# A change to a kernel

A Trainium2 kernel in Tile for eight cores. Each change is traced through the code before it is run; then its result is given, and at the end why.

## The inputs

From the reference program:

~~~python
D_MODEL = 2048
BATCH = 1
SEQ = 512
DEPTH = 1
HEAD_DIM = 128
ROPE_THETA = 10000.0
BLOCK = 128
A_PATTERNS = ((128, 1), (512, 4), (2048, 16))
A_HEADS_PER_GROUP = 4
A_GROUPS = len(A_PATTERNS)
A_HEADS = A_HEADS_PER_GROUP * A_GROUPS
A_QKV = A_HEADS * HEAD_DIM
A_OUT = A_HEADS_PER_GROUP * HEAD_DIM
B_Q_HEADS = 8
B_KV_HEADS = 2
B_GROUP = B_Q_HEADS // B_KV_HEADS
B_WINDOW = 128
B_Q = B_Q_HEADS * HEAD_DIM
B_KV = B_KV_HEADS * HEAD_DIM
IN_COLS = 3 * A_QKV + B_Q + 2 * B_KV + 2 * D_MODEL
PEER_HEADS = 8
PEER_QDIM = 256
PEER_HALF = PEER_QDIM // 2
N_KEYS = 128
N_EXPERTS = N_KEYS * N_KEYS
PEER_TOPK = 16
PEER_CHUNK = 128
PLE_DIM = 256
LN_EPS = 1e-5
DN_ALPHA = (2 * DEPTH) ** 0.25
DN_BETA = (8 * DEPTH) ** -0.25
kernel_name = "hybrid_dilated_swa_peer_deepnorm"
_drawn_inputs = setup_float32
def setup_float32(seed: int = 0) -> dict:
    key = jax.random.key(0)
    ks = jax.random.split(key, 18)
    f = jnp.float32
    def nrm(k, shape, scale):
        return jax.random.normal(k, shape, f) * scale
    return {
        "x": nrm(ks[0], (BATCH, SEQ, D_MODEL), 1.0),
        "p": nrm(ks[1], (DEPTH, BATCH, SEQ, PLE_DIM), 1.0),
        "w_in": nrm(ks[2], (DEPTH, D_MODEL, IN_COLS), D_MODEL ** -0.5),
        "sinks": nrm(ks[3], (DEPTH, B_Q_HEADS), 0.5),
        "w_branch_a": nrm(ks[4], (DEPTH, A_OUT, D_MODEL), A_OUT ** -0.5),
        "w_branch_b": nrm(ks[5], (DEPTH, B_Q, D_MODEL), B_Q ** -0.5),
        "w_out": nrm(ks[6], (DEPTH, D_MODEL, D_MODEL), DN_BETA * D_MODEL ** -0.5),
        "ln1_g": 1.0 + nrm(ks[7], (DEPTH, D_MODEL), 0.02),
        "ln1_b": nrm(ks[8], (DEPTH, D_MODEL), 0.02),
        "peer_wq": nrm(ks[9], (DEPTH, D_MODEL, PEER_HEADS * PEER_QDIM), D_MODEL ** -0.5),
        "peer_subkeys": nrm(ks[10], (DEPTH, PEER_HEADS, 2, N_KEYS, PEER_HALF), PEER_HALF ** -0.5),
        "peer_u": nrm(ks[11], (DEPTH, N_EXPERTS, D_MODEL), D_MODEL ** -0.5),
        "peer_v": nrm(ks[12], (DEPTH, N_EXPERTS, D_MODEL), DN_BETA * PEER_HEADS ** -0.5),
        "ple_gate": nrm(ks[13], (DEPTH, D_MODEL, D_MODEL), D_MODEL ** -0.5),
        "ple_proj": nrm(ks[14], (DEPTH, PLE_DIM, D_MODEL), DN_BETA * PLE_DIM ** -0.5),
        "ln2_g": 1.0 + nrm(ks[15], (DEPTH, D_MODEL), 0.02),
        "ln2_b": nrm(ks[16], (DEPTH, D_MODEL), 0.02),
    }
def setup_float32(seed=0):
    import zlib
    import numpy as np
    out = dict(_drawn_inputs(seed))
    spreads = {}
    factors = {'sinks': 8.0, 'ln2_g': 2.748, 'ln2_b': 2.901}
    for name, (base, spread) in spreads.items():
        noise = np.random.default_rng([zlib.crc32(name.encode()), seed]).standard_normal(out[name].shape)
        drawn = base * np.exp(spread * noise) if base else spread * noise
        out[name] = __import__('jax').numpy.asarray(drawn.astype(out[name].dtype))
    for name, factor in factors.items():
        out[name] = (out[name] * factor).astype(out[name].dtype)
    return out
def setup_inputs():
    return {k: jnp.asarray(v).astype(jnp.bfloat16) for k, v in setup_float32(0).items()}
~~~

## The kernel

This version passes the check below. Parts that the changes do not touch are left out, as marked.

~~~python
import numpy as np
import concourse.bass as bass
import concourse.tile as tile
from concourse import mybir
from concourse.kernels.custom_comms import mesh
BF = mybir.dt.bfloat16
F32 = mybir.dt.float32
U32 = mybir.dt.uint32
ALU = mybir.AluOpType
ACTF = mybir.ActivationFunctionType
AX = mybir.AxisListType
RG = [list(range(8))]
ALPHA = float(2.0 ** 0.25)
SCALE = float(128.0 ** -0.5)
# ... lines 15 to 29 left out
def _tables():
# ... lines 31 to 51 left out
    ident = np.eye(128, dtype=np.float32)
# ... lines 53 to 59 left out
def kernel(tc, ins, outs):
# ... lines 61 to 74 left out
    kvh = pid // 4
    x_d = ins["x"][0]
    w_d = ins["w_in"][0]
    with ExitStack() as es:
        cst = es.enter_context(tc.tile_pool(name="cst", bufs=1))
        blk = es.enter_context(tc.tile_pool(name="blk", bufs=22))
        b8 = es.enter_context(tc.tile_pool(name="b8", bufs=6))
        wk = es.enter_context(tc.tile_pool(name="wk", bufs=2))
        dr = es.enter_context(tc.tile_pool(name="dr", bufs=1, space=bass.MemoryType.DRAM))
        ps = es.enter_context(tc.tile_pool(name="ps", bufs=2, space=bass.MemoryType.PSUM))
        flip = [0]
        def evac(out, in_, scale=None, act=False):
            flip[0] += 1
            if act or flip[0] % 2:
                if scale is None:
                    nc.scalar.copy(out, in_)
                else:
                    nc.scalar.mul(out, in_, scale)
            else:
                if scale is None:
                    nc.vector.tensor_copy(out, in_)
                else:
                    nc.vector.tensor_scalar(out, in_, scale, None, ALU.mult)
        def mm():
            return ps.tile([128, 512], F32, name="mm", tag="mm", bufs=4)
        def aux():
            return ps.tile([128, 512], F32, name="aux", tag="aux", bufs=2)
        def auxt():
            return ps.tile([128, 8, 128], BF, name="auxt", tag="aux", bufs=2)
        def utr():
            return ps.tile([128, 8, 128], BF, name="utr", tag="utr", bufs=2)
# ... lines 106 to 109 left out
        def sm2(shape, dt, name):
            return wk.tile(shape, dt, name=name, tag="t2", bufs=6)
# ... lines 112 to 119 left out
        with tc.manual_schedule(engines={mybir.EngineType.PE}):
            clock = [0.0]
            later = []
            def after(delay, cost, fn):
                later.append((clock[0] + delay, len(later), cost, fn))
            def due(limit):
                while True:
                    ready = [e for e in later if e is not None and e[0] <= limit]
                    if not ready:
                        return
                    e = min(ready, key=lambda z: (z[0], z[1]))
                    later[e[1]] = None
                    clock[0] = max(clock[0], e[0]) + e[2]
                    e[3]()
            def pe(cost, fn, arrive=0.0):
                due(max(clock[0], arrive))
# ... lines 136 to 141 stand in the diff
            def fill():
                while any(e is not None for e in later):
                    nxt = min(e[0] for e in later if e is not None)
                    if nxt <= clock[0] or not fillers:
                        due(max(nxt, clock[0]))
                    else:
                        cost, fn = fillers.pop(0)
                        fn()
                        clock[0] += cost
            def pairs(ap):
                return ap.bitcast(F32)
            cc = cst.tile([128, 512], BF, name="cc")
            nc.scalar.dma_start(out=cc[:], in_=c_d[:, :])
            ident, swap, ones, iota = (cc[:, i * 128:(i + 1) * 128] for i in range(4))
            xr, wqd = [], []
            v = w_d[:, bass.ds(pid * 512, 512)].rearrange("(k p) c -> p k c", p=128)
            def load_quad(h):
                t = b4([128, 4, 512], BF, "wqd")
                nc.sync.dma_start(out=t[:], in_=v[:, h * 4:(h + 1) * 4, :])
                wqd.append(t)
            for tb in range(4):
                t = b4([128, 2048], BF, "xr")
                nc.sync.dma_start(out=t[:], in_=x_d[tb * 128:(tb + 1) * 128, :])
                xr.append(t)
# ... lines 166 to 169 left out
            def load_mat(col):
                t = b4([128, 16, 128], BF, "wm")
                nc.sync.dma_start(out=t[:], in_=w_d[:, bass.ds(col, 128)].rearrange("(k p) c -> p k c", p=128))
                return t
            def load_rows(dram, src=None):
                res = []
                v = dram.rearrange("(a c i s) n -> a i c s n", a=4, c=8, s=2)
                for h in range(2):
                    t = b4([128, 8, 256], BF, "wrows")
                    if src is not None:
                        hold(t[0:1, 0, 0:1], src)
                    for a in range(4):
                        nc.sync.dma_start(out=t[a * 32:(a + 1) * 32].rearrange("p (c s) n -> p c s n", s=2), in_=v[a][:, h * 4:(h + 1) * 4])
                    res.append(t)
                return lambda k, c: res[k // 8][:, k % 8, c * 128:(c + 1) * 128]
            def load_pair(dram, src=None):
                res = []
                v = dram.rearrange("(k p) c -> p k c", p=128)
                for h in range(2):
                    t = b4([128, 8, 256], BF, "wpair")
                    if src is not None:
                        hold(t[0:1, 0, 0:1], src)
                    nc.sync.dma_start(out=t[:], in_=v[:, h * 8:(h + 1) * 8, :])
                    res.append(t)
                return lambda k, c: res[k // 8][:, k % 8, c * 128:(c + 1) * 128]
            w_sn = load_mat(4096 + pid * 128 + kvh * 1024)
            load_quad(3)
            rp = b4([128, 2, 1024], BF, "rp")
            nc.sync.dma_start(out=rp[:, :, 0:512], in_=rope_d[:, :, :].rearrange("a p t -> p a t"))
            nc.sync.dma_start(out=rp[:, :, 512:768], in_=rope_d[:, :, bass.ds(par * 256, 256)].rearrange("a p t -> p a t"))
            nc.sync.dma_start(out=rp[:, :, 768:1024], in_=rope_d[:, :, bass.ds(256 - par * 256, 256)].rearrange("a p t -> p a t"))
            w_qB = load_mat(4608 + pid * 128)
            mb = cst.tile([128, 256], BF, name="mb")
            nc.sync.dma_start(out=mb[:], in_=mb_d[:, :])
            snk_b = cst.tile([128, 1], BF, name="snk_b")
# ... lines 205 to 211 stand in the diff
                nc.sync.dma_start(out=xo[a * 32:(a + 1) * 32], in_=xv[bass.ds(pid % 4, 1), bass.ds(kvh, 1), a].rearrange("q e j b f -> (q e j) b f"))
            gw = [load_pair(w_d[:, bass.ds(6144 + n * 2048 + pid * 256, 256)]) for n in range(2)]
            xT = [t8([128, 8, 512], BF, "xT") for _ in range(2)]
            def x_block(tb):
                for h in range(2):
                    t = utr() if h else auxt()
                    for k in range(8):
                        nc.tensor.transpose(t[:, k, :], xr[tb][:, (h * 8 + k) * 128:(h * 8 + k + 1) * 128], ident)
                    ov = xT[h][:].rearrange("p k (a m) -> p k a m", a=2)[:, :, :, tb * 64:(tb + 1) * 64]
                    evac(ov, t[:].rearrange("p k (m a) -> p k a m", a=2))
            def xall(k):
                return xT[k // 8][:, k % 8, :]
            uts, urs, wqs, after_norm = [], [], [], []
            hT = [None, None]
            def u_fetch(src=None):
                if len(urs) < 16 and (len(urs) < 4 or after_norm):
                    ec = len(urs)
                    if src is None and 4 <= ec < 8:
                        src = after_norm[0]
                    ur = b4([128, 4, 512], BF, "ur")
                    if src is not None:
                        hold(ur[0:1, 0, 0:1], src)
                    v = ins["peer_u"][0][ec * 128:(ec + 1) * 128, :].rearrange("(b j) (a f) -> a j b f", b=4, a=4)
                    for a in range(4):
                        nc.sync.dma_start(out=ur[a * 32:(a + 1) * 32], in_=v[a])
                    urs.append(ur)
            def u_load():
                ec = len(uts)
# ... lines 240 to 245 stand in the diff
                for c in range(0, 8, 2):
                    nc.vector.transpose(dst[:, c:c + 2], src[:, c:c + 2])
                u_fetch()
            wo = []
            lnt = b4([128, 512], BF, "lnt")
            nc.gpsimd.memset(lnt[:], 0.0)
            for n, nm in enumerate(("ln1_g", "ln1_b")):
                for a in range(4):
                    nc.sync.dma_start(out=lnt[a * 32 + n:a * 32 + n + 1, :], in_=ins[nm][0:1, a * 512:(a + 1) * 512])
            lng = cst.tile([8, 2, 256], BF, name="lng")
            for n, nm in enumerate(("ln2_g", "ln2_b")):
                nc.sync.dma_start(out=lng[:, n, :], in_=ins[nm][0].rearrange("(d f) -> d f", d=8))
            eps = cst.tile([128, 1], F32, name="eps")
            nc.gpsimd.memset(eps[:], 1e-5)
            sel = cst.tile([8, 128], BF, name="sel")
            nc.sync.dma_start(out=sel[:], in_=sel_d[:, :])
            tok = cst.tile([128, 128], F32, name="tok")
            nc.sync.dma_start(out=tok[:], in_=tok_d[:, :])
            wba = b4([128, 4, 256], BF, "wba")
            nc.sync.dma_start(out=wba[:], in_=ins["w_branch_a"][0].rearrange("(k p) c -> p k c", p=128))
            wbb = b4([128, 8, 256], BF, "wbb")
            nc.sync.dma_start(out=wbb[:], in_=ins["w_branch_b"][0].rearrange("(k p) c -> p k c", p=128))
            for k in range(2):
                t = b4([128, 2048], BF, "wo")
                nc.sync.dma_start(out=t[:], in_=ins["w_out"][0][k * 128:(k + 1) * 128, :])
                wo.append(t)
            wop = []
            def permute_wo():
                for k in range(2):
                    t = b4([128, 16, 128], BF, "wop")
                    for e in range(2):
                        nc.gpsimd.tensor_scalar(t[:].rearrange("p (c s) (a i) -> p s c a i", s=2, a=4)[:, e],
                                                wo[k][:].rearrange("p (a c i s) -> p s c a i", a=4, c=8, s=2)[:, e], 0.5, None, ALU.mult)
                    wop.append(t)
            wbr = [wba, wbb]
            zs = t8([128, 8, 512], BF, "zs")
            zr = t8([128, 8, 512], BF, "zr")
# ... lines 283 to 287 left out
            def quad_first(tb):
                for j in range(4):
                    if tb == 0:
                        quads[j] = mm()
                    for k in range(4):
                        nc.tensor.matmul(quad_cols(quads[j][:], tb), wqd[0][:, k, j * 128:(j + 1) * 128], quad_cols(xall(k), tb), start=tb == 0 and k == 0, stop=False)
            def quad(j, part):
                q = quads[j]
                for k in range(part * 4, part * 4 + 4):
                    nc.tensor.matmul(q[:], wqd[k // 4][:, k % 4, j * 128:(j + 1) * 128], xall(k), start=False, stop=k == 15)
                if part < 3:
                    return
                nc.scalar.copy(zs[:, 2 * j, :], q[:])
                nc.vector.tensor_copy(zs[:, 2 * j + 1, 0:256], q[:, 256:512])
                nc.vector.tensor_copy(zs[:, 2 * j + 1, 256:512], q[:, 0:256])
            def single(w, dst, q):
                def part(p):
                    for k in range(p * 4, p * 4 + 4):
                        nc.tensor.matmul(q[:], w[:, k, :], xall(k), start=k == 0, stop=k == 15)
                    if p == 3:
                        nc.scalar.copy(dst, q[:])
                for p in range(4):
                    pe(1.05, lambda: part(p))
            zq = cst.tile([128, 512], BF, name="zq")
# ... lines 312 to 316 left out
            def quad_parts(part):
                for j in range(4):
                    pe(1.05, lambda: quad(j, part))
            quad_parts(1)
            quad_parts(2)
            def blocks(ap):
# ... lines 323 to 350 stand in the diff
            vB = cst.tile([128, 4, 128], BF, name="vB")
            qAt = cst.tile([128, 768], BF, name="qAt")
            kA0 = cst.tile([128, 512], BF, name="kA0")
            kA12 = cst.tile([128, 512], BF, name="kA12")
            vA0 = cst.tile([128, 4, 128], BF, name="vA0")
# ... lines 356 to 390 stand in the diff
                n = len(pieces)
# ... lines 392 to 397 stand in the diff
                    for m in range(c0, m1):
                        nc.tensor.matmul(s[:, (m - c0) * 128:(m - c0 + 1) * 128], pieces[m][0], pieces[m][1], start=True, stop=True)
                    last = m1 == n
# ... lines 401 to 434 stand in the diff
            orB = t8([128, 8, 512], BF, "orB")
            ob_v = osB[:].rearrange("p (a m) -> p a m", a=2)
            left = [4, 2]
            def done_b():
# ... lines 439 to 444 stand in the diff
                    ag(orA[:], osA[:])
                    after(3.0, 0.0, lambda: None)
            def attend_b(b):
                pcs = [(nat(qB, b), nat(kB, kb), vB[:, kb, :]) for kb in ((b - 1, b) if b else (0,))]
                attend("b", pcs, mb[:, (0 if b else 128):256], snk[:, 0:1], ob_v[:, :, b * 64:(b + 1) * 64],
                       done_b)
            def attend_a(u):
                sl = slice(u * 128, (u + 1) * 128)
                pcs = [(qAt[:, sl], nat(kA0, kb), vA0[:, kb, :]) for kb in ((1, 2, 3) if u else (0, 1))]
                for g in (1, 2):
                    for kb in range(u + 1):
                        qo, ko = g * 256, (g - 1) * 256
# ... lines 457 to 481 stand in the diff
            sg = b4([128, 4, 2, 256], BF, "sg")
            def gate(h, n, c):
                st = [0]
                q = []
# ... lines 486 to 494 stand in the diff
                        nc.scalar.activation(sg[:, n * 2 + c, h, :], q[0][:, 0:256], ACTF.Tanh, scale=0.5)
                return part
            for h in range(2):
# ... lines 498 to 508 stand in the diff
            nc.sync.dma_start(out=pr[:], in_=ins["p"][0][0].rearrange("(b t) c -> t b c", t=128))
            skT = cst.tile([128, 2, 128], BF, name="skT")
            pT = cst.tile([128, 2, 512], BF, name="pT")
            xm = cst.tile([128, 16, 64], BF, name="xm")
# ... lines 513 to 518 stand in the diff
                lnf = wk.tile([128, 8, 32, 2], BF, name="lnf", tag="mg")
                nc.vector.transpose(pairs(lnf[:].rearrange("p c j s -> p (c j s)")).rearrange("p (c j) -> p c j", c=8),
                                    pairs(lnt[:]).rearrange("p (c i) -> p c i", c=8))
                nc.vector.tensor_copy(lnp[:].rearrange("p n (c s) -> p n c s", s=2), lnf[:, :, 0:2, :].rearrange("p c n s -> p n c s"))
                t = utr()
                for c in range(2):
                    nc.tensor.transpose(t[:, c, :], sk[:, c, :], ident)
                nc.scalar.copy(skT[:], t[:, 0:2, :])
            def p_table():
                t = utr()
                for tb in range(4):
                    for h in range(2):
                        nc.tensor.transpose(t[:, h * 4 + tb, :], pr[:, tb, h * 128:(h + 1) * 128], ident)
                for c in range(2):
                    for a in range(2):
# ... lines 534 to 540 stand in the diff
                warm = wk.tile([128, 1], F32, name="warm", tag="warm")
                nc.scalar.activation(warm[:], y[:, 0, 0:1], ACTF.Sqrt, scale=0.0)
                nc.scalar.activation(cat[:, :, 1, :], y, ACTF.Square)
                def stats():
                    st = aux()
                    for c in range(16):
                        nc.tensor.matmul(st[:, 0:2 * n], ones, cat[:, c, :, :], start=c == 0, stop=c == 15)
                    mu, e2 = st[:, 0:n], st[:, n:2 * n]
                    mv = wk.tile([128, 3, n], F32, name="mv", tag="mv")
                    nc.vector.tensor_copy(mv[:, 2, :], mu)
                    nc.vector.tensor_tensor(mv[:, 0, :], mv[:, 2, :], mv[:, 2, :], ALU.mult)
                    nc.vector.scalar_tensor_tensor(mv[:, 1, :], e2, 1e-5, mv[:, 0, :], ALU.add, ALU.subtract)
                    nc.scalar.activation(mv[:, 1, :], mv[:, 1, :], ACTF.Sqrt)
                    shp = [128, 16, n]
                    nc.vector.tensor_tensor(y, y, mv[:, 2:3, :].to_broadcast(shp), ALU.subtract)
                    nc.vector.tensor_tensor(y, y, lnp[:, gi, :].unsqueeze(2).to_broadcast(shp), ALU.mult)
                    nc.vector.reciprocal(mv[:, 1, :], mv[:, 1, :])
                    nc.vector.tensor_tensor(y, y, mv[:, 1:2, :].to_broadcast(shp), ALU.mult)
                    nc.vector.tensor_tensor(dst, y, lnp[:, gi + 1, :].unsqueeze(2).to_broadcast(shp), ALU.add)
                    after(1.5 + 0.08 * n, 0.0, cont)
                    if then is not None:
                        after(0.2, 0.3, then)
                after(1.25, 0.55, stats)
            h1f = cst.tile([128, 16, 64], F32, name="h1f")
            oA = orA[:].rearrange("p (j a) (r t) -> p j (a r) t", j=4, r=4)
            def branch(h, c, mg):
                hs = slice(h * 32, (h + 1) * 32)
                y = mm()
                for i in range(8):
                    nc.tensor.matmul(y[:, 256:512], wbr[1][:, i, c * 128:(c + 1) * 128],
                                     orB[:, i, :].rearrange("p (r t) -> p r t", r=8)[:, :, hs], start=i == 0, stop=i == 7)
                for j in range(4):
                    nc.tensor.matmul(y[:, 0:256], wbr[0][:, j, c * 128:(c + 1) * 128], oA[:, j, :, hs], start=j == 0, stop=j == 3)
                m1 = wk.tile([128, 2, 256], BF, name="m1", tag="m1")
                for a in range(2):
                    nc.vector.scalar_tensor_tensor(m1[:, a, :], sg[:, a * 2 + c, h, :], 1.0, y[:, a * 256:(a + 1) * 256], ALU.add, ALU.mult)
                nc.vector.tensor_tensor(mg[:, c, :], m1[:, 0, :], m1[:, 1, :], ALU.add)
            def w_out_part(c2, mg, ms):
                q = mm()
                for ci in range(2):
                    c = c2 * 2 + ci
                    for k in range(2):
                        nc.tensor.matmul(q[:, ci * 256:(ci + 1) * 256], wop[k][:, c, :], mg[:, k, :], start=k == 0, stop=k == 1)
                evac(ms[:, :, c2 * 2:c2 * 2 + 2, :], q[:].rearrange("p (c s t) -> p s c t", c=2, s=8), act=True)
            def mixed(h, mr):
                hs = slice(h * 32, (h + 1) * 32)
                q = aux()
                for r in range(8):
                    nc.tensor.matmul(q[:], ident, mr[:, r, :], start=r == 0, stop=r == 7)
                y = h1f[:, :, hs]
                nc.vector.scalar_tensor_tensor(y, xm[:, :, hs], ALPHA, q[:].rearrange("p (c t) -> p c t", c=16), ALU.mult, ALU.add)
                h1s = wk.tile([128, 16, 32], BF, name="h1s", tag="h1s", bufs=1)
                def cont():
                    hT[h] = t8([128, 8, 512], BF, "hT")
                    ag(hT[h][:], h1s[:].rearrange("p c t -> p (c t)"))
                    after(5.2, 4.2, lambda: queries(h))
                    if h == 0:
                        after_norm.append(h1s[0:1, 0, 0:1])
                        for _ in range(2):
                            u_load()
                        u_fetch()
# ... lines 602 to 604 left out
            tv = cst.tile([128, 4, 2, 16], F32, name="tv")
            ti = cst.tile([128, 4, 2, 16], U32, name="ti")
            bv = cst.tile([128, 4, 16], F32, name="bv")
            bi = cst.tile([128, 4, 16], U32, name="bi")
            gs = cst.tile([128, 4, 2], F32, name="gs")
            pk = cst.tile([128, 4, 3, 16], BF, name="pk")
            ksend = cst.tile([16, 3, 512], BF, name="ksend")
            iota16 = iota8[:, 0:16, 0]
            gr = [None, None]
            def top16(vals, idx, src, scratch):
# ... lines 615 to 621 left out
            def queries(h):
# ... lines 623 to 629 left out
                if h == 0:
                    waiting.append(lambda: scores(h, qT))
# ... lines 632 to 722 left out
            def embed_add(h, pls):
                plr = sm2([128, 8, 64], BF, "plr")
                a2a(plr[:], pls[h][:].rearrange("p s c t -> p s (c t)"))
                nc.gpsimd.tensor_scalar(hbp[:, :, h * 32:(h + 1) * 32], plr[:].rearrange("p s (c t) -> p (s c) t", c=2), 0.5, None, ALU.mult)
            on_gate = [[], []]
            gls = []
            def weigh(h, ec, gl):
                gv = gl[:, h * 256:(h + 1) * 256].rearrange("p (b r t) -> p b r t", b=2, r=8)
                nc.vector.tensor_tensor(gv, gv, gr[h][:, :, ec, :].rearrange("p r (b t) -> p b r t", b=2), ALU.mult)
            def expert(ec, h):
                q = mm()
                for k in range(16):
                    nc.tensor.matmul(q[:, 0:256], uts[ec][:, k // 2, :, k % 2], hk(h, k).rearrange("p r (b t) -> p b r t", b=2), start=k == 0, stop=k == 15)
                if ec // 4 == len(gls):
                    gls.append(b4([128, 4, 512], BF, "gl"))
                gl = gls[ec // 4][:, ec % 4, :]
                nc.scalar.activation(gl[:, h * 256:(h + 1) * 256], q[:, 0:256], ACTF.Gelu)
                if gr[h] is None:
                    on_gate[h].append(lambda: weigh(h, ec, gl))
                else:
                    weigh(h, ec, gl)
            fill()
            for h in range(2):
                mg = wk.tile([128, 2, 256], BF, name="mg", tag="mg")
                ms = t8([128, 8, 16, 32], BF, "ms")
                mr = t8([128, 8, 512], BF, "mr")
                while fillers and h == 1:
                    cost, fn = fillers.pop(0)
                    pe(cost, fn)
                for c in range(2):
                    pe(1.6, lambda c=c: branch(h, c, mg))
                if h == 0 and fillers:
                    cost, fn = fillers.pop(0)
                    pe(cost, fn)
                for c2 in range(8):
                    pe(0.55, lambda c2=c2: w_out_part(c2, mg, ms))
                a2a(mr[:], ms[:].rearrange("p s c t -> p s (c t)"))
                after(4.3 if h == 0 else 8.0, 2.1, lambda h=h, mr=mr: mixed(h, mr))
            pj = cst.tile([128, 2, 256], BF, name="pj")
            nc.sync.dma_start(out=pj[:], in_=ins["ple_proj"][0].rearrange("(k p) c -> p k c", p=128))
            hbp = wk.tile([128, 16, 64], BF, name="hbp", tag="ra")
            pls = [wk.tile([128, 8, 2, 32], BF, name="pls", tag="m1") for _ in range(2)]
            vt = []
            def v_fetch():
                ec = len(vt)
                if ec < 16:
                    t = b4([128, 2048], BF, "vt")
                    nc.sync.dma_start(out=t[:], in_=ins["peer_v"][0][ec * 128:(ec + 1) * 128, :])
                    vt.append(t)
            def row_tables():
                q = aux()
# ... lines 774 to 776 left out
                for e in range(2):
                    nc.gpsimd.tensor_scalar(stk[:, e, e * 16:(e + 1) * 16], tok[:, 0:16], 2048.0, None, ALU.mult)
                hb = wk.tile([128, 16, 64], BF, name="hb", tag="ra")
                nc.gpsimd.tensor_tensor(h1f[:], h1f[:], lnp[:, 1, :].unsqueeze(2).to_broadcast([128, 16, 64]), ALU.add)
                nc.gpsimd.tensor_scalar(hb[:], h1f[:], ALPHA, None, ALU.mult)
                hrow = b8.tile([64, 2048], BF, name="hrow", tag="b8")
                def second():
                    for h in range(2):
                        t = utr()
                        for c in range(8):
                            nc.tensor.transpose(t[0:64, c, :], hbp[:, h * 8 + c, :], ident)
                        evac(act=True, out=hrow[:, h * 1024:(h + 1) * 1024], in_=t[0:64, :, :].rearrange("p c d -> p (c d)"))
                    hv = hrow[:].rearrange("t (a c i s) -> t s c a i", a=4, c=8, s=2)
                    for h in range(2):
                        t = utr()
                        for c in range(8):
                            nc.tensor.transpose(t[0:64, c, :], hb[:, h * 8 + c, :], ident)
                        for e in range(2):
                            ov = hv[:, e, h * 4:(h + 1) * 4]
                            nc.vector.tensor_tensor(ov, ov, t[0:64].rearrange("t (c s) (a i) -> t s c a i", s=2, a=4)[:, e], ALU.add)
# ... lines 797 to 801 left out
                after(2.0, 2.2, second)
# ... lines 803 to 805 left out
            def next_due():
                ts = [e[0] for e in later if e is not None]
# ... lines 808 to 811 left out
            while n[1] < 16:
                while len(uts) < min(16, n[0] + 4):
                    u_load()
                if len(uts) == 16:
                    room = 22 - (16 - n[1]) - 4 - (2 if pg is not None and n[1] < 12 else 0)
                    while len(vt) < min(room, 16):
                        v_fetch()
                if n[1] == 4 and pg is None:
                    pg = load_rows(ins["ple_gate"][0])
# ... lines 821 to 826 stand in the diff
                    if n[1] in (10, 11):
                        pe(4.8, lambda c=n[1] - 10: embed(c, pls))
                        if n[1] == 11:
                            for h in range(2):
                                embed_add(h, pls)
                    if n[1] == 14:
                        pe(0.3, row_tables)
                else:
                    due(max(next_due(), clock[0]))
# ... lines 836 to 839 left out
            def v_part(b, c4, snd):
                q = mm()
                for ec in range(16):
                    if ec == 8:
                        due(clock[0] + 2.1)
                    nc.tensor.matmul(q[:], gls[ec // 4][:, ec % 4, b * 128:(b + 1) * 128], vt[ec][:, c4 * 512:(c4 + 1) * 512], start=ec == 0, stop=ec == 15)
                evac(snd[:, c4 * 512:(c4 + 1) * 512], q[:], act=True)
            def v_block(d):
                q = mm()
                for ec in range(16):
                    nc.tensor.matmul(q[:, 0:256], gls[ec // 4][:, ec % 4, 384:512], vt[ec][:, d * 256:(d + 1) * 256], start=ec == 0, stop=ec == 15)
                sd = wk.tile([128, 256], BF, name="sd", tag="m1")
                nc.scalar.copy(sd[:, 0:112], q[:, 0:112])
                nc.vector.tensor_copy(sd[:, 112:256], q[:, 112:256])
                rd = wk.tile([128, 256], BF, name="rd", tag="mg")
# ... lines 855 to 914 left out
~~~

## The check

Each version is built for the chip and then run in the instruction-level simulator with its race detector on. The run must end, and the outputs must be finite and agree with the reference within bounds. A version can fail by a data race, a semaphore race, a deadlock, NaN or inf, wrong values, a read of memory that it has not written, or a refusal by the build. The simulator fills memory that was never written with NaN and refuses most reads of bytes that still belong to an earlier tile. Tile gives a tile its slot at its first write; tiles of one tag take their slots in the order in which the code first writes them, while other ready work may be reordered; a deadlock over slots is found when the kernel is built. The race detector takes semaphore waits and drains, with what follows from them, as order. Queue order serves between TensorE's matmuls and transposes, except in the row-tile case below; on another engine it does not order a compute instruction's write after an earlier compute instruction's read, whatever the distance. It also counts as data races, when nothing orders them, two engines on one PSUM bank and 32-partition quadrant, reads included; two matmuls from different row tiles of one tiling mode into one bank and quadrant; and two Pool instructions in which different Q7 cores both read or both write the same 16 partitions, the cores being counted from each operand's start partition. A wait on an engine's compute instruction covers its earlier compute instructions. Most reads of SBUF or PSUM bytes last written under another tensor's name are refused, padding included.

## Change 1, to the kernel above

~~~diff
--- before.py
+++ after.py
@@ -136,6 +136,12 @@
                 clock[0] = max(clock[0], arrive)
                 fn()
                 clock[0] += cost
+            def after_at(t, cost, fn):
+                after(t - clock[0], cost, fn)
+            lanes = {"v": 0.0, "a": 0.0}
+            def lane(k, ready, dur):
+                lanes[k] = max(lanes[k], ready) + dur
+                return lanes[k]
             fillers = []
             def hold(dst, src):
                 nc.vector.tensor_copy(dst, src)
@@ -205,7 +211,7 @@
             nc.sync.dma_start(out=snk_b[:], in_=ins["sinks"][0:1, :].to_broadcast([128, 1]))
             ma = b4([128, 1408], BF, "ma")
             nc.sync.dma_start(out=ma[:], in_=ma_d[bass.ds(par, 1), :, :].rearrange("a p t -> p (a t)"))
-            snk = cst.tile([128, 2], F32, name="snk")
+            snk = cst.tile([128, 1], F32, name="snk")
             xo = b4([128, 2, 512], BF, "xo")
             xv = x_d.rearrange("(q b j e) (a f) -> q e a j b f", q=4, b=2, e=2, a=4)
             for a in range(4):
@@ -240,6 +246,8 @@
                 if ec == len(urs):
                     u_fetch()
                 ut = b4([128, 8, 128, 2], BF, "ut")
+                if ec < 4:
+                    nc.vector.tensor_copy(ut[0:1, 0:8:2, 0, 0], osA[0:1, 128:132])
                 uts.append(ut)
                 dst = pairs(ut[:].rearrange("p c e s -> p (c e s)")).rearrange("p (c b j) -> p c b j", c=8, b=4)
                 src = pairs(urs[ec][:].rearrange("p b f -> p (b f)")).rearrange("p (b c i) -> p c b i", b=4, c=8)
@@ -323,28 +331,33 @@
                 return ap.rearrange("p (b a m) -> p a b m", b=4, a=2)
             def halves(ap):
                 return ap.rearrange("p (a b m) -> p a b m", a=2, b=4)
-            def roped(src, tab, dst, in_blocks):
+            have = {}
+            def roped(name, src, tab, dst, in_blocks, t0):
                 n, w = src.shape[1], src.shape[2]
-                a = wk.tile([128, 2, 768], BF, name="ra", tag="ra")
+                a = wk.tile([128, 2, 768], BF, name="ra", tag="ra") if name in ("kB", "kA12") else wk.tile([128, 2, 768], BF, name="rw", tag="w4", bufs=3)
+                t0 = lane("v", t0 + 0.3, 0.2 + n * w * 0.001)
                 for e in range(2):
                     nc.vector.tensor_tensor(a[:, e, 0:n * w].rearrange("p (n w) -> p n w", n=n), src,
                                             tab[:, e:e + 1, :].to_broadcast([128, n, w]), ALU.mult)
                 def second():
                     for c0 in range(0, n * w, 512):
                         m = min(512, n * w - c0)
-                        r = aux()
+                        r = mm() if c0 else aux()
                         nc.tensor.matmul(r[:, 0:m], ident, a[:, 0, c0:c0 + m], start=True, stop=False)
                         nc.tensor.matmul(r[:, 0:m], swap, a[:, 1, c0:c0 + m], start=False, stop=True)
                         if in_blocks:
                             nc.scalar.copy(blocks(dst), halves(r[:]))
                         else:
                             nc.scalar.copy(dst[:, c0:c0 + m], r[:, 0:m])
-                after(1.3, n * w * 0.001, second)
+                    have[name] = lane("a", clock[0] + 0.26, 0.05 + n * w * 0.0009)
+                    join(name)
+                after_at(t0 + 0.15, n * w * 0.00105, second)
             def tokens_major(src, n, o):
                 t = utr()
                 for b in range(n):
-                    nc.tensor.transpose(t[:, b, :], src[:, b * 128:(b + 1) * 128], ident)
+                    nc.tensor.transpose(t[:, b, :], src(b), ident)
                 nc.scalar.copy(o[:], t[:, 0:n, :])
+                lane("a", clock[0] + 0.26, 0.1 * n + 0.06)
             tab_t, tab_o, tab_ox = rp[:, :, 0:512], rp[:, :, 512:768], rp[:, :, 512:1024]
             qB = cst.tile([128, 512], BF, name="qB")
             kB = cst.tile([128, 512], BF, name="kB")
@@ -356,35 +369,32 @@
             vA1 = cst.tile([128, 2, 128], BF, name="vA1")
             vA2 = cst.tile([128, 2, 128], BF, name="vA2")
             zf = zrn[:].rearrange("p r t -> p (r t)")
-            def consume_a():
-                roped(zr[:, 3:4, :], tab_ox, kA0[:], True)
-                roped(zr[:, 0:3, 0:256], tab_o, qAt[:], False)
-                roped(zr[:, 4:6, 0:256], tab_o, kA12[:], False)
+            def consume_a(t0):
+                roped("kA0", zr[:, 3:4, :], tab_ox, kA0[:], True, t0)
+                roped("qA", zr[:, 0:3, 0:256], tab_o, qAt[:], False, t0)
+                roped("kA12", zr[:, 4:6, 0:256], tab_o, kA12[:], False, t0)
                 u_fetch(zr[0:1, 0, 0:1])
                 wqs.append(load_rows(ins["peer_wq"][0], zr[0:1, 0, 0:1]))
                 u_fetch(zr[0:1, 0, 0:1])
-                v_ = sm2([128, 512], BF, "v_")
-                nc.vector.tensor_copy(blocks(v_[:]), halves(zr[:, 6, :]))
-                after(1.5, 0.3, lambda: tokens_major(v_[:], 4, vA0))
-                after(0.5, 0.15, lambda: tokens_major(zr[:, 7, 0:256], 2, vA1))
+                va = sm2([128, 512], BF, "va")
+                nc.vector.tensor_copy(blocks(va[:]), halves(zr[:, 6, :]))
+                lane("v", t0, 0.2)
+                after_at(t0 + 3.5, 0.15, lambda: tokens_major(lambda b: zr[:, 7, b * 128:(b + 1) * 128], 2, vA1))
+                after_at(t0 + 3.0, 0.3, lambda: tokens_major(lambda b: va[:, b * 128:(b + 1) * 128], 4, vA0))
                 permute_wo()
-                join("a")
-            def consume_b():
+            def consume_b(t0):
                 kz = sm2([128, 512], BF, "kz")
                 nc.vector.tensor_copy(kz[:], zf[:, bass.ds(2048 + kvh * 512, 512)])
-                roped(kz[:].unsqueeze(1), tab_t, kB[:], True)
-                v_ = sm2([128, 512], BF, "v_")
+                roped("kB", kz[:].unsqueeze(1), tab_t, kB[:], True, lane("v", t0 + 0.4, 0.2))
                 vz = sm2([128, 512], BF, "vz")
-                nc.vector.tensor_copy(vz[:], zf[:, bass.ds(3072 + kvh * 512, 512)])
-                nc.vector.tensor_copy(blocks(v_[:]), halves(vz[:]))
-                after(2.5, 0.3, lambda: tokens_major(v_[:], 4, vB))
+                nc.vector.tensor_copy(blocks(vz[:]), halves(zf[:, bass.ds(3072 + kvh * 512, 512)]))
+                after_at(t0 + 5.5, 0.3, lambda: tokens_major(lambda b: vz[:, b * 128:(b + 1) * 128], 4, vB))
                 v2 = sm2([128, 256], BF, "v2")
                 nc.vector.tensor_copy(v2[:], zf[:, bass.ds(pid * 256, 256)])
-                after(2.5, 0.15, lambda: tokens_major(v2[:], 2, vA2))
-                join("b")
-            def consume_q():
-                roped(zq[:].unsqueeze(1), tab_t, qB[:], True)
-                join("q")
+                after_at(t0 + 5.6, 0.15, lambda: tokens_major(lambda b: v2[:, b * 128:(b + 1) * 128], 2, vA2))
+                lane("v", t0, 0.4)
+            def consume_q(t0):
+                roped("qB", zq[:].unsqueeze(1), tab_t, qB[:], True, t0)
             def nat(t, b):
                 return t[:, b * 128:(b + 1) * 128]
             def attend(kind, pieces, mask, init, dst, done=None):
@@ -392,6 +402,10 @@
                 w = n * 128
                 sm = wk.tile([128, 896], F32, name="sm", tag="w4", bufs=3)
                 mx = wk.tile([128, 5], F32, name="mx", tag="mx", bufs=6)
+                sink = 1 if kind == "b" else 0
+                if sink:
+                    nc.vector.tensor_copy(sm[:, w:w + 1], snk[:, 0:1])
+                t = clock[0] + 0.26
                 for c0 in range(0, n, 4):
                     s = mm()
                     m1 = min(n, c0 + 4)
@@ -401,34 +415,38 @@
                     sl = slice(c0 * 128, m1 * 128)
                     nc.vector.tensor_tensor_reduce(sm[:, sl], s[:, 0:(m1 - c0) * 128], mask[:, sl], 1.0, init if c0 == 0 else mx[:, 4:5],
                                                    ALU.add, ALU.max, mx[:, 0:1] if last else mx[:, 4:5])
+                    t = lane("v", t, 0.15 + (m1 - c0) * 0.118)
                 nc.vector.tensor_scalar(mx[:, 1:2], mx[:, 0:1], -SCALE, None, ALU.mult)
+                t = lane("v", t, 0.07)
                 pb = sm2([128, 896], BF, "pb")
-                nc.scalar.activation(pb[:, 0:w], sm[:, 0:w], ACTF.Exp, bias=mx[:, 1:2], scale=SCALE, accum_out=mx[:, 2:3])
-                if kind == "b":
-                    nc.scalar.activation(mx[:, 3:4], snk[:, 1:2], ACTF.Exp, bias=mx[:, 1:2])
-                    nc.vector.tensor_tensor(mx[:, 2:3], mx[:, 2:3], mx[:, 3:4], ALU.add)
-                nc.vector.reciprocal(mx[:, 2:3], mx[:, 2:3])
+                nc.scalar.activation(pb[:, 0:w + sink], sm[:, 0:w + sink], ACTF.Exp, bias=mx[:, 1:2], scale=SCALE, accum_out=mx[:, 2:3])
+                t = lane("a", t + 0.12, 0.27 + 0.109 * n)
                 def second():
-                    t = utr()
-                    for m in range(n):
-                        nc.tensor.transpose(t[:, m, :], pb[:, m * 128:(m + 1) * 128], ident)
+                    nc.vector.reciprocal(mx[:, 2:3], mx[:, 2:3])
+                    dg = wk.tile([128, 128], BF, name="dg", tag="ob", bufs=3)
+                    nc.vector.tensor_scalar(dg[:], ident, mx[:, 2:3], None, ALU.mult)
                     pt = sm2([128, 7, 128], BF, "pt")
-                    evac(pt[:, 0:n, :], t[:, 0:n, :])
+                    for c0 in range(0, n, 4):
+                        m1 = min(n, c0 + 4)
+                        tq = ps.tile([128, 4, 128], F32, name="tq", tag="utr", bufs=2)
+                        for m in range(c0, m1):
+                            nc.tensor.matmul(tq[:, m - c0, :], pb[:, m * 128:(m + 1) * 128], dg[:], start=True, stop=True)
+                        if m1 == 4:
+                            nc.scalar.copy(pt[:, c0:m1, :], tq[:, 0:m1 - c0, :])
+                            r = lane("a", clock[0] + 0.26, 0.48)
+                        else:
+                            nc.vector.tensor_copy(pt[:, c0:m1, :], tq[:, 0:m1 - c0, :])
+                            r = lane("v", clock[0] + 0.26, 0.1 + (m1 - c0) * 0.12)
                     def third():
                         o = aux()
                         for m in range(n):
-                            nc.tensor.matmul(o[:, 0:128], pt[:, m, :], pieces[m][2], start=m == 0, stop=m == n - 1)
-                        ob = wk.tile([128, 128], BF, name="ob", tag="ob", bufs=3)
-                        nc.vector.tensor_scalar(ob[:], o[:, 0:128], mx[:, 2:3], None, ALU.mult)
-                        def fourth():
-                            t2 = auxt()
-                            nc.tensor.transpose(t2[:, 0, :], ob[:], ident)
-                            nc.scalar.copy(dst, t2[:, 0, :] if kind == "a" else t2[:, 0, :].rearrange("p (a m) -> p a m", a=2))
-                            if done is not None:
-                                done()
-                        after(0.6 + n * 0.07, 0.07, fourth)
-                    after(0.6 + n * 0.18, n * 0.07, third)
-                after(1.2 + n * 0.35, n * 0.07, second)
+                            nc.tensor.matmul(o[:, 0:128], pieces[m][2], pt[:, m, :], start=m == 0, stop=m == n - 1)
+                        nc.scalar.copy(dst, o[:, 0:128] if kind == "a" else o[:, 0:128].rearrange("p (a m) -> p a m", a=2))
+                        lane("a", clock[0] + 0.26, 0.2)
+                        if done is not None:
+                            done()
+                    after_at(r + 0.15, n * 0.07, third)
+                after_at(t + 0.5, n * 0.07, second)
             osA = cst.tile([128, 256], BF, name="osA")
             osB = cst.tile([128, 512], BF, name="osB")
             orA = b4([128, 8, 256], BF, "orA")
@@ -439,6 +457,7 @@
                 left[0] -= 1
                 if left[0] == 0:
                     ag(orB[:], osB[:])
+                    after(4.4, 0.0, lambda: None)
             def done_a():
                 left[1] -= 1
                 if left[1] == 0:
@@ -457,25 +476,29 @@
                         pcs.append((qAt[:, qo + u * 128:qo + (u + 1) * 128], kA12[:, ko + kb * 128:ko + (kb + 1) * 128], (vA1 if g == 1 else vA2)[:, kb, :]))
                 attend("a", pcs, ma[:, 512:1408] if u else ma[:, 0:512], -3e38, osA[:, sl],
                        done_a)
-            joined = []
-            def join(kind):
-                joined.append(kind)
-                if "a" in joined and "b" in joined and len(joined) == 2 or kind != "q" and len(joined) == 3:
-                    after(2.6, 0.4, lambda: attend_a(1))
-                    after(3.4, 0.4, lambda: attend_a(0))
-                if len(joined) == 3:
-                    for b in range(4):
-                        after(4.0 + 1.2 * b, 0.3, lambda b=b: attend_b(b))
+            started = set()
+            def join(name):
+                a, b = {"kA0", "qA", "kA12"}, {"kB", "qB"}
+                if "a" not in started and a <= set(have):
+                    started.add("a")
+                    t = max(have[k] for k in a) + 0.15
+                    after_at(t, 0.5, lambda: attend_a(1))
+                    after_at(t + 0.01, 0.28, lambda: attend_a(0))
+                if "b" not in started and b <= set(have):
+                    started.add("b")
+                    t = max(max(have[k] for k in b) + 0.15, clock[0] + 0.9)
+                    for n in range(4):
+                        after_at(t + 0.5 * n, 0.07 if n == 0 else 0.14, lambda n=n: attend_b(n))
             single(w_sn, zsn[:], aux())
             ag(zrn[:], zsn[:])
-            after(4.6, 0.0, consume_b)
+            after(4.9, 0.0, lambda t=clock[0] + 4.5: consume_b(t))
             quad_parts(3)
             a2a(zr[:], zs[:])
-            after(4.4, 0.0, consume_a)
+            after(4.9, 0.0, lambda t=clock[0] + 4.9: consume_a(t))
             single(w_qB, zq[:], mm())
-            after(0.8, 0.0, consume_q)
+            due(clock[0] - 0.5)
+            consume_q(clock[0] + 0.7)
             nc.vector.tensor_scalar(snk[:, 0:1], snk_b[:], 1.0 / SCALE, None, ALU.mult)
-            nc.vector.tensor_copy(snk[:, 1:2], snk_b[:])
             iot = cst.tile([128, 128, 8], BF, name="iot")
             nc.vector.tensor_copy(iot[:], iota.unsqueeze(2).to_broadcast([128, 128, 8]))
             iota8 = iot[:]
@@ -486,9 +509,9 @@
                 def part():
                     if st[0] == 0:
                         q.append(mm())
-                    for k in range(st[0], st[0] + 8):
+                    for k in range(st[0], st[0] + 4):
                         nc.tensor.matmul(q[0][:, 0:256], gw[n](k, c), xall(k).rearrange("p (r t) -> p r t", r=8)[:, :, h * 32:(h + 1) * 32], start=k == 0, stop=k == 15)
-                    st[0] += 8
+                    st[0] += 4
                     if st[0] == 16:
                         if h == 1 and n == 1:
                             u_load()
@@ -498,11 +521,11 @@
                 for n in range(2):
                     for c in range(2):
                         part = gate(h, n, c)
-                        for _ in range(2):
+                        for _ in range(4):
                             if h == 0:
-                                pe(1.05, part)
+                                pe(0.53, part)
                             else:
-                                fillers.append((1.05, part))
+                                fillers.append((0.53, part))
             sk = wk.tile([128, 2, 128], BF, name="sk", tag="m1")
             nc.sync.dma_start(out=sk[:], in_=ins["peer_subkeys"][0][0].rearrange("c n d -> n c d"))
             pr = wk.tile([128, 4, 256], BF, name="pr", tag="w4", bufs=3)
@@ -513,6 +536,7 @@
             lnp = cst.tile([128, 2, 16], F32, name="lnp")
             def tables():
                 xf = wk.tile([128, 8, 64, 2], BF, name="xf", tag="ra")
+                hold(xf[0:1, 0, 0, 0:1], osA[0:1, 128:129])
                 nc.vector.transpose(pairs(xf[:].rearrange("p c t s -> p (c t s)")).rearrange("p (c b j) -> p c b j", c=8, b=2),
                                     pairs(xo[:].rearrange("p b f -> p (b f)")).rearrange("p (b c i) -> p c b i", b=2, c=8))
                 nc.scalar.copy(xm[:].rearrange("p (c s) t -> p c s t", s=2), xf[:].rearrange("p c t s -> p c s t"))
@@ -534,7 +558,6 @@
                         nc.vector.tensor_copy(pT[:, c, :].rearrange("p (h a r t) -> p a r h t", h=2, a=2, r=4)[:, a],
                                               t[:, c * 4:(c + 1) * 4, :].rearrange("p r (h t a) -> p a r h t", h=2, a=2)[:, a])
             fillers.append((0.15, tables))
-            fillers.append((0.6, p_table))
             def layer_norm(y, n, gi, dst, cont, then=None):
                 cat = wk.tile([128, 16, 2, n], BF, name="cat", tag="cat", bufs=1)
                 nc.vector.tensor_copy(cat[:, :, 0, :], y)
@@ -821,6 +844,8 @@
                 if seen[0] and n[0] < 16 and (n[0] <= n[1] or (not seen[1] and n[0] < 8)):
                     pe(2.1, lambda: expert(n[0], 0))
                     n[0] += 1
+                    if n[0] == 4:
+                        pe(0.6, p_table)
                 elif seen[1]:
                     pe(2.1, lambda: expert(n[1], 1))
                     n[1] += 1
~~~

### Trace

1. Hunks in order.
 - `after_at` and `lane` add build-time bookkeeping of the `clock[0]` and `lanes` kind.
 - `snk` shrinks to [128, 1].
 - `u_load` gains a write of `ut[0:1, 0:8:2, 0, 0]` from `osA[0:1, 128:132]` for ec < 4.
 - `roped` takes a name and t0, uses tag `w4` or `ra`, takes `mm()` for c0 > 0, and calls `join(name)`.
 - `tokens_major` takes a function; `va`, `vz`, `kz` and `v2` use tag `t2`.
 - `attend` puts the sink in column w of `sm`, adds `dg` (tag `ob`) and `tq` (tag `utr`), and drops the fourth stage.
 - `done_b` adds a no-op due 4.4 later.
 - `join` is rewritten and the consume delays change.
 - Gate parts go from 8 matmuls at 1.05 to 4 at 0.53, in both the pe and filler forms.
 - `tables` holds on `osA`. `p_table` leaves the fillers and runs at `n[0] == 4`.

2. Sink algebra. `snk` is sink/SCALE, and `sm[:, w:w+1]` gets it by a Vector copy. Exp with scale SCALE and bias -SCALE*max gives exp(sink - SCALE*max), and `accum_out` sums it in. For kind b, w is at most 256, so column w fits in 896. For kind a, `sink` is 0 and no unwritten column is read. `snk` is traced right after `consume_q`, before any `pe` can fire `attend_b`. This closes.

3. New matmuls. `tq[:, m - c0, :]` is pb_m.T @ dg, that is [key, query] scaled per query by the reciprocal. Then `matmul(o, pieces[m][2], pt[:, m, :])` gives v.T @ pt = [d, query], the layout that the old final transpose gave. `tq` is 4*128*4 = 2048 bytes, one bank. Each of its matmuls has start=True and none accumulates; the Trainium skill's PSUM page says start clears the bits and not the data, so the earlier columns survive. For n = 7 the chunks are 0..3 (`m1 == 4`, Scalar) and 4..6 (Vector). For n = 4 one Scalar chunk runs, and for n = 1 or 2 Vector. All of `pt` that is read is written.

4. Slots of `t2` (6). The order is zsn, kz, vz, v2, va, then the pbs and pts of six attends. Beyond that each attend keeps at most one tile alive at a PE position: pb until its `tq` matmuls, then pt; only a1, with two chunks, can hold both between them, when b0, b1 and b2 are already done. Five others plus one is six, so no wait turns backwards. `mx` has six slots for six attends. An `sm` is freed by its Exp, without PE.

5. Does anything read `osA`, `xm` or the v tiles in code before the write? PE order is made by the clock, so it is run by hand, with 0 at the end of `single(w_sn)`.
 - `quad_parts(3)` ends at 4.20; consume_a is due at 9.10.
 - In `single(w_qB)`, consume_b fires at 5.25, the kB second at 6.30 (to 6.84), and the end is 8.94. The qB second is due at 10.80.
 - Gate h = 0, 16 parts. Part 2 fires consume_a; part 4 fires vB and vA2; part 5 fires qB (clock 12.05), which sets b0..b3 at 12.97, 13.47, 13.97 and 14.47. Part 6 fires kA0, vA0 and qA (14.22). Part 7 fires vA1, b0, kA12, b1, b2 and b3 (15.93), and sets a1 at 16.73 and a0 at 16.74.
 - Part 9 fires b0's second, a1 and a0 (17.84). Parts 10 and 11 fire the seconds of b1, b2 and b3 and b0's third. Part 13 fires b1's third. Part 14 fires b2's third, a1's second (21.75), and b3's third (21.89), so the orB no-op is due at 26.29. Part 15 fires a0's second (22.70) and part 16 fires a1's third (23.72). The end is 24.25.
 The v tiles are all written in code before any third that reads them.

6. `fill()` starts at 24.25. a0's third, due 23.59, fires (24.53). `done_a` sets a no-op at 27.53. Fillers run while clock is below that: 24.53, 25.06, 25.59, 26.12, 26.65, 27.18. Six of them run and the clock ends at 27.71. The orB no-op costs 0. Nothing is left in `later`, so `fill` returns with 10 gate parts and `tables` still queued.

7. `osA` holds. The first `u_load` from a gate comes at the twelfth filler, and osA columns 128:256 were written by a1's third in step 5. The shapes are [1, 4] on both sides, and the transposes then overwrite those elements. This is safe.

8. The h loop. For h = 0 two branches run (30.91), one filler runs (31.44), and eight `w_out_part` run (35.84). Then `after(4.3 if h == 0 else 8.0, 2.1, ... mixed(h, mr))` sets mixed(0) at 40.14. For h = 1, `while fillers and h == 1` runs 9 gate parts at 0.53 = 4.77. Before the ninth part the clock is 40.08, so mixed(0) is not due; after it the clock is 40.61.

9. The next call is `pe(0.15, tables)`. `pe` begins with `due(max(clock[0], arrive))`, with limit 40.61. mixed(0), due 40.14, is run there, before `tables`. `mixed` issues `scalar_tensor_tensor(y, xm[:, :, hs], ALPHA, ...)`. In the printed lines the only writer of `xm` is `nc.scalar.copy(xm[:]...` inside `tables`, which is traced after. Tile orders accesses by the code, so the read stands before the first write of a tile that has no slot or data. That is a read of memory never written.

10. How firm is this? Eight gate parts would take 4.24 and be safe; nine take 4.77. The number run in `fill` is set by the 3.0 after `done_a`: six parts of 0.53. One more would run only if a0's third (23.59) were later than the start of `fill()` (24.25), and it is not, by 0.66. Lines 166 to 169, 283 to 287, 312 to 316 and 602 to 604 are left out; an unseen entry in `later` or `fillers` could shift this.

11. `p_table`: `pr` keeps one of three `w4` slots until expert 4. Uses of `w4` in the left-out lines cannot be checked. `pT` is read by `embed` at n[1] = 10 at the earliest, after n[0] = 4. `halves(zf[:, bass.ds(...)])` is an ordinary strided SBUF read on Vector and is legal.

12. Weighing. The attention algebra, the slots and the holds close. The finer gate fillers leave `tables` behind mixed(0) in the issue order, by 0.47 on the build-time clock, and this order is fixed at build on every schedule. The forecast is a read of `xm` before any write; the doubt lies in the thin margin and the omitted lines.

Verdict before the run: it reads memory that it has not written, or goes out of bounds (chance of passing: 27 in 100).

### Result

The version read memory that it had not written, or went out of bounds.

~~~text
concourse.bass_interp.WorkerFailure: Worker process crashed during simulation: 1 (exit code 1), 2 (exit code 1), 4 (exit code 1), 5 (exit code 1), 6 (exit code 1), 7 (exit code 1), 8 (exit code 1)
Worker 1 raised RuntimeError: Attempt to read data for sbuf tensor xm_803 (id: 107) accessed memory that's uninitialized
(The other workers' errors are in this exception's `raised`, and on stderr.)
~~~

## Trying a fix

Step 9 already found this: `xm_803` is the `xm` that `mixed(0)` reads, fired at the head of `pe(0.15, tables)`. `tables` must precede `mixed(0)` yet follow the `osA` write it holds on. Directly after `fill()` both hold, whatever the gate margins.

~~~diff
--- before.py
+++ after.py
@@ -558,5 +558,4 @@
                         nc.vector.tensor_copy(pT[:, c, :].rearrange("p (h a r t) -> p a r h t", h=2, a=2, r=4)[:, a],
                                               t[:, c * 4:(c + 1) * 4, :].rearrange("p r (h t a) -> p a r h t", h=2, a=2)[:, a])
-            fillers.append((0.15, tables))
             def layer_norm(y, n, gi, dst, cont, then=None):
                 cat = wk.tile([128, 16, 2, n], BF, name="cat", tag="cat", bufs=1)
@@ -766,4 +765,5 @@
                     weigh(h, ec, gl)
             fill()
+            pe(0.15, tables)
             for h in range(2):
                 mg = wk.tile([128, 2, 256], BF, name="mg", tag="mg")
~~~

`fill()` returns only when `later` is empty, so `osA` is written, and `mixed(0)` is queued only after this call. `xm`, `lnp` and `skT` therefore all precede their readers. `xo`, `lnt` and `sk` free their slots earlier; `xf`, `lnf` and the `utr` tile wait only for earlier work. Clock times shift by 0.15, which leaves nine gate parts before `mixed(0)`. The remaining risk is a second fault in the new attention or left-out lines, hidden by the first. Chance of passing: 77 in 100.

The patched version passed the check.

The check confirms that `pe(0.15, tables)` directly after `fill()` puts the writes of `xm` ahead of `mixed(0)`; the patched version was not run on a chip. It cures the fault and keeps the finer gate parts, but `tables` is no longer a filler and now stands ahead of the first `branch`. By the order of the code, a call just before the `after` that queues `mixed(0)` would also put the write first. That `skT` precedes its readers rests on left-out lines.

## Why change 1 failed

The deciding rule comes from the code: `due` runs ready entries in time order, whatever data they need, so an untimed filler that writes a tile can fall behind a timed reader.

Before the change only a small margin of the build clock protected these lines. If `done_a`'s 3.0 gap fell inside `fill()` there (not recounted), three parts of 1.05 and the one at h == 0 left at most four: 4.2 against 4.3.

A chip would be harmed: the program itself reads the tile before writing it, so arbitrary bytes enter `h1f`.

The trace in hindsight. The forecast was right. Steps 8 and 9 decided it, and their counts hold on recounting.

The result bears out step 10's weighing: the unseen entries in `later` or `fillers` that it feared did not remove the fault. Step 11 left the `w4` uses open. The error came during simulation, so the build had found no deadlock over the `w4` slots, and the patched version, which leaves `p_table` at expert 4, passed the whole check. The trace named no second fault, and none showed.

To carry over. When a hand-made issue order is driven by a build-time clock and a change alters the cost or number of its fillers, rerun that clock and check that each filler that writes a tile is issued before the timed entry that reads it.
